# A change to a kernel

A Trainium2 kernel in Tile for eight cores. Each change is traced through the code before it is run; then its result is given, and at the end why.

## The inputs

From the reference program:

~~~python
D_MODEL = 1024
BATCH = 1
SEQ = 256
DEPTH = 2
CONV_DIM = D_MODEL // 2
CONV_WIDTH = 31
POOL_WINDOWS = (2, 4, 8, 16)
N_POOL_GROUPS = len(POOL_WINDOWS)
POOL_DIM = D_MODEL // 2
POOL_GROUP_DIM = POOL_DIM // N_POOL_GROUPS
POOL_GROUP_OUT = D_MODEL // N_POOL_GROUPS
IN_SPLITS = (CONV_DIM, 2 * CONV_DIM, 2 * CONV_DIM + POOL_DIM, 2 * CONV_DIM + POOL_DIM + D_MODEL)
IN_COLS = 2 * CONV_DIM + POOL_DIM + 2 * D_MODEL
D_FF = 2816
N_EXPERTS = 8
TOP_K = 2
D_FF_EXPERT = 3584
RMS_EPS = 1e-6
LN_EPS = 1e-5
kernel_name = "hybrid_conv_pool_gated_moe_trunk"
_drawn_inputs = setup_float32
def setup_float32(seed: int = 0) -> dict:
    key = jax.random.key(0)
    ks = iter(jax.random.split(key, 32))
    n_dense = (DEPTH + 1) // 2
    n_moe = DEPTH // 2
    f32 = jnp.float32
    def nrm(shape, scale):
        return jax.random.normal(next(ks), shape, f32) * scale
    def gain(shape):
        return 1.0 + 0.02 * jax.random.normal(next(ks), shape, f32)
    return {
        "x": nrm((BATCH, SEQ, D_MODEL), 1.0),
        "mix_norm": gain((DEPTH, D_MODEL)),
        "w_in": nrm((DEPTH, D_MODEL, IN_COLS), D_MODEL ** -0.5),
        "conv_dw": nrm((DEPTH, CONV_WIDTH, CONV_DIM), CONV_WIDTH ** -0.5),
        "conv_dw_b": nrm((DEPTH, CONV_DIM), 0.02),
        "conv_ln_g": gain((DEPTH, CONV_DIM)),
        "conv_ln_b": nrm((DEPTH, CONV_DIM), 0.02),
        "w_conv_out": nrm((DEPTH, CONV_DIM, D_MODEL), CONV_DIM ** -0.5),
        "w_pool": nrm((DEPTH, N_POOL_GROUPS, POOL_GROUP_DIM, POOL_GROUP_OUT), POOL_GROUP_DIM ** -0.5),
        "pool_scale": gain((DEPTH, D_MODEL)),
        "w_out": nrm((DEPTH, D_MODEL, D_MODEL), D_MODEL ** -0.5),
        "ffn_norm": gain((DEPTH, D_MODEL)),
        "dense_w_gate": nrm((n_dense, D_MODEL, D_FF), D_MODEL ** -0.5),
        "dense_w_up": nrm((n_dense, D_MODEL, D_FF), D_MODEL ** -0.5),
        "dense_w_down": nrm((n_dense, D_FF, D_MODEL), D_FF ** -0.5),
        "router_w": nrm((n_moe, D_MODEL, N_EXPERTS), D_MODEL ** -0.5),
        "moe_w_gate": nrm((n_moe, N_EXPERTS, D_MODEL, D_FF_EXPERT), D_MODEL ** -0.5),
        "moe_w_up": nrm((n_moe, N_EXPERTS, D_MODEL, D_FF_EXPERT), D_MODEL ** -0.5),
        "moe_w_down": nrm((n_moe, N_EXPERTS, D_FF_EXPERT, D_MODEL), D_FF_EXPERT ** -0.5),
        "final_norm": gain((D_MODEL,)),
    }
def setup_float32(seed=0):
    import zlib
    import numpy as np
    out = dict(_drawn_inputs(seed))
    spreads = {}
    factors = {}
    for name, (base, spread) in spreads.items():
        noise = np.random.default_rng([zlib.crc32(name.encode()), seed]).standard_normal(out[name].shape)
        drawn = base * np.exp(spread * noise) if base else spread * noise
        out[name] = __import__('jax').numpy.asarray(drawn.astype(out[name].dtype))
    for name, factor in factors.items():
        out[name] = (out[name] * factor).astype(out[name].dtype)
    return out
def setup_inputs():
    return {k: jnp.asarray(v).astype(jnp.bfloat16) for k, v in setup_float32(0).items()}
~~~

## The kernel

This version passes the check below. Parts that the changes do not touch are left out, as marked.

~~~python
import numpy as np
import ml_dtypes
from concourse import bass, mybir
BF = mybir.dt.bfloat16
F32 = mybir.dt.float32
I32 = mybir.dt.int32
AF = mybir.ActivationFunctionType
ALU = mybir.AluOpType
AX = mybir.AxisListType
T = 256
D = 1024
C = 96
FF = 3584
NFT = FF // 128
EIGHT = ("core_a", "core_b", "hbm")
GROUPS = [list(range(8))]
WINDOWS = (2, 4, 8, 16)
def input_shard_spec():
    return {
        "conv_dw": (None, None, EIGHT),
        "conv_dw_b": (None, EIGHT),
        "conv_ln_g": (None, EIGHT),
        "conv_ln_b": (None, EIGHT),
        "w_conv_out": (None, None, EIGHT),
        "w_pool": (None, ("core_a", "core_b"), None, "hbm"),
        "pool_scale": (None, EIGHT),
        "w_out": (None, None, EIGHT),
        "dense_w_gate": (None, None, EIGHT),
        "dense_w_up": (None, None, EIGHT),
        "dense_w_down": (None, None, EIGHT),
# ... lines 31 to 35 left out
CB = {}
CB_N = 0
def _tables():
# ... lines 39 to 62 left out
    t = np.arange(256)
    pcb = np.zeros((8, 128, 384), np.float32)
    pcf = np.zeros((8, 128, 16), np.float32)
    for c in range(8):
        w = WINDOWS[c // 2]
        d = t[None, :] - t[:, None]
        band = ((d >= 0) & (d < w)) / np.minimum(t + 1, w)[None, :] - (d == 0)
        pcb[c, :, 0:256] = band[0:128, :]
        pcb[c, :, 256:384] = band[128:, 128:]
        pcf[c, :, c] = 1.0
        pcf[c, :, 8:8 + c] = 1.0
    return cb, boff, cf, foff, pcb.astype(ml_dtypes.bfloat16), pcf
def kernel(tc, ins, outs):
    nc = tc.nc
# ... lines 77 to 83 left out
    V, A, PE, G = nc.vector, nc.scalar, nc.tensor, nc.gpsimd
# ... lines 85 to 88 left out
    const = es.enter_context(tc.sbuf_pool(name="const", bufs=1))
    late = es.enter_context(tc.sbuf_pool(name="late", bufs=1))
    work = es.enter_context(tc.sbuf_pool(name="work", bufs=2))
    ps = es.enter_context(tc.psum_pool(name="ps", bufs=6))
    psa = es.enter_context(tc.psum_pool(name="psa", bufs=2))
    gu = es.enter_context(tc.sbuf_pool(name="gu", bufs=1))
    def pst(name="pt"):
        return ps.tile([128, 512], F32, name=name, tag="ps")
    def psb(name="pb"):
        return ps.tile([128, 1024], BF, name=name, tag="ps")
    cb = const.tile([128, cb_np.shape[1]], BF, name="cb")
    cf = const.tile([128, cf_np.shape[1]], F32, name="cf")
    pcb = const.tile([128, 384], BF, name="pcb")
    pcf = const.tile([128, 16], F32, name="pcf")
    def B(n):
        o, w = boff[n]
        return cb[:, o:o + w]
    def Fc(n):
        o, w = foff[n]
        return cf[:, o:o + w]
# ... lines 109 to 111 left out
    early = early_cm.__enter__()
    def rsqrt(y, x, a):
        V.tensor_scalar(y.bitcast(I32), x.bitcast(I32), -0.5, float(0x5F375A86), ALU.mult, ALU.add)
        V.tensor_tensor(a, x, y, ALU.mult)
        V.tensor_tensor(a, a, y, ALU.mult)
        V.scalar_tensor_tensor(x, a, -10.0 / 3.0, a, ALU.add, ALU.mult)
        V.tensor_scalar(x, x, 0.375, 1.875, ALU.mult, ALU.add)
        V.tensor_tensor(y, y, x, ALU.mult)
    xt = early.tile([128, 3, D], BF, name="xt", tag="xt_wdd")
    for i in range(2):
        ld.dma_start(out=xt[:, i, :], in_=ins["x"][0, i * 128:(i + 1) * 128, :])
    A.dma_start(out=cb[:, 0:128], in_=cb_d[:, 0:128])
    xo = early.tile([128, 2, 128], BF, name="xo")
    rows = const.tile([16, 128], BF, name="rows")
    rowb = const.tile([24, 128], BF, name="rowb")
    dwr = const.tile([62, 128], BF, name="dwr")
    COL_MIX0, COL_MIX1, COL_FFN0, COL_FFN1 = 0, 8, 16, 24
    def dup(ap):
        return ap.unsqueeze(1).broadcast_to((ap.shape[0], 2, 64))
    A.dma_start(out=rows[:], in_=ins["mix_norm"][:, :].rearrange("l (k p) -> (l k) p", p=128))
    A.dma_start(out=dwr[:].rearrange("r (h c) -> r h c", h=2), in_=dup(ins["conv_dw"][:, :, :].rearrange("l k c -> (l k) c")))
    G.dma_start(out=rowb[0:16, :], in_=ins["ffn_norm"][:, :].rearrange("l (k p) -> (l k) p", p=128))
    G.dma_start(out=rowb[16:18, :], in_=ins["pool_scale"][:, :])
    for r, nm in ((18, "conv_dw_b"), (20, "conv_ln_g"), (22, "conv_ln_b")):
        G.dma_start(out=rowb[r:r + 2, :].rearrange("r (h c) -> r h c", h=2), in_=dup(ins[nm][:, :]))
    rw_b = const.tile([128, 8], BF, name="rw_b")
    G.dma_start(out=rw_b[:], in_=ins["router_w"][0, :, :])
    vf = const.tile([128, 40], F32, name="vf")
    dwf = const.tile([128, 62], F32, name="dwf")
    wi = ins["w_in"]
    def load_win1(pool):
        w = pool.tile([128, 8, 512], BF, name="win1", tag="win")
        wl = wi[1].rearrange("(k p) c -> p k c", p=128)
        for kk in (0, 4):
            k4 = slice(kk, kk + 4)
            q(w[:, k4, 0:64], wl[:, k4, bass.ds(pid * 64, 64)], 128)
            q(w[:, k4, 64:128], wl[:, k4, bass.ds(pid * 64 + 512, 64)], 128)
            q(w[:, k4, 128:256], wl[:, k4, bass.ds((pid // 2) * 128 + 1024, 128)], 256)
            q(w[:, k4, 256:384], wl[:, k4, bass.ds(pid * 128 + 1536, 128)], 256)
            q(w[:, k4, 384:512], wl[:, k4, bass.ds(pid * 128 + 2560, 128)], 256)
        return w
    def load_win(l, pool):
        w = pool.tile([128, 8, 512], BF, name=f"win{l}", tag="win")
        wl = wi[l].rearrange("(k p) c -> p k c", p=128)
        ld.dma_start(out=w[:, :, 0:64], in_=wl[:, :, bass.ds(pid * 64, 64)])
        ld.dma_start(out=w[:, :, 64:128], in_=wl[:, :, bass.ds(pid * 64 + 512, 64)])
        ld.dma_start(out=w[:, :, 128:256], in_=wl[:, :, bass.ds((pid // 2) * 128 + 1024, 128)])
        ld.dma_start(out=w[:, :, 256:384], in_=wl[:, :, bass.ds(pid * 128 + 1536, 128)])
        ld.dma_start(out=w[:, :, 384:512], in_=wl[:, :, bass.ds(pid * 128 + 2560, 128)])
        return w
    def load_rest(l, pool):
        wp = pool.tile([128, 128], BF, name=f"wp{l}")
        q(wp[:], ins["w_pool"][l, 0, :, :], 64)
        wc = pool.tile([64, 8, 128], BF, name=f"wc{l}")
        q(wc[:], ins["w_conv_out"][l].rearrange("(r p) c -> p r c", p=64), 256)
        wo = pool.tile([128, 8, 128], BF, name=f"wo{l}")
        q(wo[:], ins["w_out"][l].rearrange("(p k) c -> p k c", k=8), 256)
        return wp, wc, wo
    win = [load_win(0, early), None]
    queue = []
    def q(dst, src, kb):
        queue.append((dst, src, kb))
    def burst(inst, kb):
        first = inst
        while queue and kb > 0:
            d, sr, n = queue.pop(0)
            i = ld.dma_start(out=d, in_=sr)
            kb -= n
            if first is not None:
                tc.add_manual_dep(i.ins, first.ins.name, mybir.DependencyInfo(
                    mybir.DependencyClass.Sync, mybir.DependencyReason.DATA), reason="paced weight stream")
                first = None
# ... lines 184 to 189 left out
    wdg = early.tile([128, 8, 352], BF, name="wdg")
    for kk in range(0, 8, 2):
        q(wdg[:, kk:kk + 2, :], ins["dense_w_gate"][0].rearrange("(k p) c -> p k c", p=128)[:, kk:kk + 2, :], 176)
    STt = late.tile([128, 8, 4], F32, name="st")
    ST = [STt, STt]
    Yt = late.tile([64, 8, 2, 128], BF, name="y")
    Y = [Yt, Yt]
    Mt = late.tile([128, 8, T], BF, name="m")
    M = [Mt, Mt]
    Lp = Mt
    Xa = late.tile([128, 8, T], BF, name="x")
    Xb = Xa
    SSa = late.tile([128, 8, 2], F32, name="ss")
    SSb = SSa
    XT = Xa[:].rearrange("p r (i f) -> p r i f", i=2)
    ARt = gu.tile([128, 16, T], BF, name="ar", tag="moe_w_up6")
    AR = [Lp[:], ARt[:, 0:8, :], ARt[0:96, 8:16, :]]
    LG = late.tile([128, 8, 18], F32, name="lg")
    cc_cm = tc.collective(replica_groups=GROUPS, sems=15,
                          shared_outs=[t[:] for t in (STt, Yt, Mt, Xa, SSa, LG, ARt)])
    cc = cc_cm.__enter__()
    sem_i = [0]
    def bcast(dst, src, pat, kind="repeat", **kw):
        s = cc.sems[sem_i[0]]
        sem_i[0] += 1
        inc = cc.remote_dma_broadcast_einops(dst, src, remote_sem=s, **{kind: pat}, **kw)
        cc.wait_inc(s, inc, acquire=[dst])
    wsrc = const.tile([128, 256], BF, name="wsrc")
    V.memset(wsrc[:], 1.0)
    pwarm = psa.tile([128, 512], F32, name="pwarm", tag="psa")
    def warm(n):
        for _ in range(n):
            PE.matmul(pwarm[:, 0:256], wsrc[:, 0:128], wsrc[:], start=True, stop=True)
    warm(14)
    pv = psb("pv")
# ... lines 225 to 229 left out
    hT = early.tile([128, 8, T], BF, name="hT", tag="hT")
    ss0 = work.tile([128, 2], F32, name="ss0", bufs=1)
    hx_t = early.tile([128, 8, 352], BF, name="hx", tag="hx_wdu")
    hx = hx_t[:].rearrange("p k f -> p (k f)")[:, 0:D]
    for i in range(2):
        A.activation(hx, xt[:, i, :], AF.Square, accum_out=ss0[:, i:i + 1])
    for k in range(8):
        pt = psb()
        for i in range(2):
            PE.transpose(pt[:, i * 128:(i + 1) * 128], xt[:, i, k * 128:(k + 1) * 128], B("ident"))
        V.tensor_scalar(hT[:, k, :], pt[:, 0:T], vf[:, k:k + 1], None, ALU.mult)
    wdu = early.tile([128, 8, 352], BF, name="wdu", tag="hx_wdu")
    for kk in range(0, 8, 2):
        q(wdu[:, kk:kk + 2, :], ins["dense_w_up"][0].rearrange("(k p) c -> p k c", p=128)[:, kk:kk + 2, :], 176)
    wdd_t = early.tile([128, 3, D], BF, name="wdd", tag="xt_wdd")
    wdd = wdd_t[:].rearrange("p a b -> p (a b)")
# ... lines 246 to 253 left out
    gfin = const.tile([128, 256], BF, name="gfin")
# ... lines 255 to 258 left out
    def queue_gu(j):
        for nm, lst in (("moe_w_gate", wg_t), ("moe_w_up", wu_t)):
            t = gu.tile([128, 8, 512], BF, name=f"{nm}{j}", tag=f"{nm}{j}")
            src = ins[nm][0, 0].rearrange("(k p) c -> p k c", p=128)
            for kk in range(8):
                q(t[:, kk, :], src[:, kk, j * 512:(j + 1) * 512], 128)
            lst.append(t)
    for j in range(6):
        queue_gu(j)
    xres = const.tile([128, T], F32, name="xres0", tag="xres", bufs=2)
    gown = const.tile([128, 3], F32, name="gown")
    gtmp = const.tile([128, 8], F32, name="gtmp")
    g_mix1, g_ffn0, g_ffn1 = gown[:, 0:1], gown[:, 1:2], gown[:, 2:3]
    def prep_b():
        pv = psb("pv")
        PE.transpose(pv[:, 0:24], rowb[:], B("ident")[0:24, 0:24])
        V.tensor_copy(vf[:, 16:40], pv[:, 0:24])
    def prep_c():
        pt = psb("pxo")
        for i in range(2):
            PE.transpose(pt[:, i * 128:(i + 1) * 128], xo[:, i, :], B("ident"))
        V.tensor_copy(xres[:], pt[:, 0:T])
        for n, c0 in ((0, COL_MIX1), (1, COL_FFN0), (2, COL_FFN1)):
            V.tensor_tensor(gtmp[:], vf[:, c0:c0 + 8], pcf[:, 0:8], ALU.mult)
            V.tensor_reduce(gown[:, n:n + 1], gtmp[:], AX.X, ALU.add)
    dgs = {}
    def diag(l, ks, eng):
        if l not in dgs:
            dgs[l] = late.tile([128, 31, 128], BF, name="diag", tag="diag")
        for k in ks:
            s1 = dwf[:, l * 31 + k:l * 31 + k + 1]
            if eng is A:
                A.activation(dgs[l][:, k, :], B("ident"), AF.Copy, scale=s1)
            else:
                eng.tensor_scalar(dgs[l][:, k, :], B("ident"), s1, None, ALU.mult)
    o375 = const.tile([128, 128], F32, name="o375")
    G.memset(o375[:], 1.0)
    u2 = late.tile([128, 286], BF, name="u2", tag="u2")
    V.memset(u2[0:64, 0:30], 0.0)
    burst(None, 1150)
    def get_rstd(SS, fill=()):
        rr = work.tile([128, 8], F32, name="rr")
        if SS is None:
            ss = ss0[:]
        else:
            V.tensor_reduce(rr[:, 0:2], SS[:].rearrange("p r f -> p f r"), AX.X, ALU.add)
            ss = rr[:, 0:2]
        V.tensor_scalar(rr[:, 2:4], ss, 1.0 / D, 1e-6, ALU.mult, ALU.add)
        rt = work.tile([128, 2], F32, name="rt")
        rsqrt(rt[:], rr[:, 2:4], rr[:, 4:6])
        dr = work.tile([128, 2, 128], F32, name="dr", tag="f", bufs=4)
        pr = pst("pr")
        for i in range(2):
            V.tensor_scalar(dr[:, i, :], B("ident"), rt[:, i:i + 1], None, ALU.mult)
            PE.matmul(pr[:, i * 128:(i + 1) * 128], o375[:], dr[:, i, :], start=True, stop=True)
        rbc = work.tile([128, T], F32, name="rbc", bufs=1)
        A.activation(rbc[:], pr[:, 0:T], AF.Copy)
        return rbc, rt
    def mixer(l, X, SS):
        w = win[l]
        wp, wc, wo = rest[l]
        pab = pst("pab")
        for k in range(8):
            PE.matmul(pab[:, 0:T], w[:, k, 0:128], X[:, k, :], start=k == 0, stop=k == 7)
        if l == 0:
            diag(0, range(22, 31), G)
            diag(0, range(13, 22), A)
            diag(0, range(0, 6), V)
        rbc_t, rtok = get_rstd(SS)
        rbc = rbc_t[:]
        if l == 0:
            diag(0, range(6, 13), V)
        src = work.tile([128, T], F32, name="sab", tag="f", bufs=4)
        V.tensor_tensor(src[:], pab[:, 0:T], rbc, ALU.mult)
        th = work.tile([64, T], F32, name="th", tag="f", bufs=4)
        A.activation(th[:], src[64:128, 0:T], AF.Tanh, scale=0.5)
        V.scalar_tensor_tensor(u2[0:64, 30:286], th[:], 1.0, src[0:64, 0:T], ALU.add, ALU.mult)
        A.activation(u2[64:128, 0:158], u2[0:64, 128:286], AF.Copy)
        if l == 0:
            prep_b()
        dwb = vf[:, 34 + l:35 + l]
        def p_proj():
            pp = pst("pp")
            for i in range(2):
                for k in range(8):
                    PE.matmul(pp[:, i * 128:(i + 1) * 128], X[:, k, i * 128:(i + 1) * 128], w[:, k, 128:256],
                              start=k == 0, stop=k == 7)
            return pp
        def gates():
            pg = pst("pg")
            for q in range(2):
                for k in range(8):
                    PE.matmul(pg[:, q * T:(q + 1) * T], w[:, k, 256 + 128 * q:384 + 128 * q], X[:, k, :],
                              start=k == 0, stop=k == 7)
            return pg
        pp = p_proj()
        pg = gates() if l else None
        pk = work.tile([128, 2, 128], BF, name="pk", tag="h", bufs=6)
        sg = work.tile([128, 512], F32, name="sg", bufs=1)
        def gate_scale():
            for q in range(2):
                V.tensor_tensor(sg[:, q * T:(q + 1) * T], pg[:, q * T:(q + 1) * T], rbc, ALU.mult)
            A.activation(sg[:], sg[:], AF.Tanh, scale=0.5)
        pc = pst("pc")
        for k in range(31):
            PE.matmul(pc[:, 0:128], dgs[l][:, k, :], u2[:, k:k + 128], start=k == 0, stop=k == 30)
        for i in range(2):
            A.activation(pk[:, i, :], pp[:, i * 128:(i + 1) * 128], AF.Copy, scale=rtok[:, i:i + 1])
        if l:
            gate_scale()
        v16 = work.tile([128, 128], BF, name="v16", bufs=1)
        A.activation(v16[:], pc[:, 0:128], AF.Identity, bias=dwb)
        sq = work.tile([128, 128], BF, name="vsq", bufs=1)
        V.tensor_tensor(sq[:], v16[:], v16[:], ALU.mult)
        p2 = pst("p2")
        PE.matmul(p2[:, 0:2], v16[:], B("hsel"), start=True, stop=True)
        PE.matmul(p2[:, 2:4], sq[:], B("hsel"), start=True, stop=True)
        sts = work.tile([128, 4], F32, name="sts")
        ev = V.tensor_copy(sts[:], p2[:, 0:4])
        bcast(ST[l][:], sts[:], "R p f -> S p R f")
        burst(ev, (1000, 1100)[l])
        pvt = psa.tile([128, 1024], BF, name="pvt", tag="psa")
        PE.transpose(pvt[:, 0:128], v16[:], B("ident"))
        if l == 0:
            pg = gates()
        else:
            warm(18)
        pd = pst("pd")
        PE.matmul(pd[:, 0:256], pk[:, 0, :], pcb[:, 0:256], start=True, stop=False)
        PE.matmul(pd[:, 128:256], pk[:, 1, :], pcb[:, 256:384], start=False, stop=True)
        dts = work.tile([128, T], BF, name="dts", tag="h", bufs=6)
        A.activation(dts[:], pd[:, 0:T], AF.Copy)
        py = pst("py")
        PE.matmul(py[:, 0:T], wp[:], dts[:], start=True, stop=True)
        S4 = work.tile([128, 16], F32, name="S4", bufs=1)
        V.tensor_reduce(S4[:, 0:4], ST[l][:].rearrange("p r f -> p f r"), AX.X, ALU.add)
        mu, va, rs, sa = S4[:, 0:2], S4[:, 4:6], S4[:, 6:8], S4[:, 8:10]
        V.scalar_tensor_tensor(va, mu, -1.0, mu, ALU.mult, ALU.mult)
        V.tensor_tensor(va, S4[:, 2:4], va, ALU.add)
        V.tensor_scalar(va, va, 0.0, 1e-5, ALU.max, ALU.add)
        rsqrt(rs, va, sa)
        zt = work.tile([128, 128], BF, name="zt", bufs=1)
        for h in range(2):
            V.tensor_scalar(zt[:, 64 * h:64 * h + 64], pvt[:, 64 * h:64 * h + 64], S4[:, h:h + 1], S4[:, 6 + h:7 + h],
                            ALU.subtract, ALU.mult)
        pz = psb("pz")
        PE.transpose(pz[:, 0:128], zt[:], B("ident"))
        ys = work.tile([128, 128], BF, name="ys", bufs=1)
        ev = A.activation(ys[:], pz[:, 0:128], AF.Silu, scale=vf[:, 36 + l:37 + l], bias=vf[:, 38 + l:39 + l])
        bcast(Y[l][:], ys[:], "R (h c) t -> S c R h t", sizes=dict(h=2))
        burst(ev, (850, 850)[l])
        warm(18)
        if l == 0:
            gate_scale()
        V.tensor_scalar(sg[:], sg[:], 0.5, 0.5, ALU.mult, ALU.add)
        if l == 0:
            prep_c()
        tp = work.tile([128, T], F32, name="tp", bufs=1)
        V.scalar_tensor_tensor(tp[:], py[:, 0:T], vf[:, 32 + l:33 + l], sg[:, T:2 * T], ALU.mult, ALU.mult)
        pyc = pst("pyc")
        for r in range(8):
            PE.matmul(pyc[:, 0:T], wc[:, r, :], Y[l][:, r, :, :], start=r == 0, stop=r == 7)
        m1 = work.tile([128, T], F32, name="m1", tag="f", bufs=4)
        V.tensor_tensor(m1[:], pyc[:, 0:T], sg[:, 0:T], ALU.mult)
        ms = work.tile([128, T], BF, name="ms", tag="h", bufs=6)
        ev = V.tensor_tensor(ms[:], m1[:], tp[:], ALU.add)
        bcast(M[l][:], ms[:], "R (a k) t -> S (R a) k t", sizes=dict(k=8))
        burst(ev, (800, 800)[l])
        warm(18)
        if l == 0:
            diag(1, range(0, 12), V)
        px = pst("px")
        for r in range(8):
            PE.matmul(px[:, 0:T], wo[:, r, :], M[l][:, r, :], start=r == 0, stop=r == 7)
        return px
    def send_x(delta, xold, g, X, SS, nm, kb):
        xrg = work.tile([128, T], F32, name="xrg", tag="f", bufs=4)
        V.tensor_scalar(xrg[:], xold[:], g, None, ALU.mult)
        xg = work.tile([128, T], BF, name="xg", tag="h", bufs=6)
        V.scalar_tensor_tensor(xg[:], delta, g, xrg[:], ALU.mult, ALU.add)
        bcast(X[:], xg[:], "R p f -> S p R f")
        xnew = const.tile([128, T], F32, name=nm, tag="xres", bufs=2)
        V.tensor_tensor(xnew[:], delta, xold[:], ALU.add)
        sq = work.tile([128, T], BF, name="sq", tag="h", bufs=6)
        A.activation(sq[:], xnew[:], AF.Square)
        p1 = pst("p1")
        for i in range(2):
            PE.matmul(p1[:, i:i + 1], sq[:, i * 128:(i + 1) * 128], B("ones")[:, 0:1], start=True, stop=True)
        s1 = work.tile([128, 2], F32, name="s1")
        ev = V.tensor_copy(s1[:], p1[:, 0:2])
        bcast(SS[:], s1[:], "R p f -> S p R f")
        burst(ev, kb)
        warm(16)
        return xnew
    px = mixer(0, hT, None)
    xres1 = send_x(px[:, 0:T], xres, g_ffn0, Xa, SSa, "xres1", 4300)
    act = early.tile([128, 3, T], BF, name="act")
    pgu = []
    def wcol(w, k, m):
        return w[:, k, 0:256].rearrange("p (c s) -> p s c", s=2)[:, m, :] if m < 2 else w[:, k, 256:352]
    for m in range(3):
        n = 128 if m < 2 else 96
        pgt = pst("pgt")
        pgu.append(pgt)
        for i, w in enumerate((wdg, wdu)):
            for k in range(8):
                PE.matmul(pgt[0:n, i * T:(i + 1) * T], wcol(w, k, m), Xa[:, k, :], start=k == 0, stop=k == 7)
        if m == 0:
            rbc, _ = get_rstd(SSa)
    for m in range(3):
        n = 128 if m < 2 else 96
        gt = work.tile([128, 2, T], BF, name="gt", tag="f", bufs=4)
        V.tensor_tensor(gt[0:n], pgu[m][0:n].rearrange("p (i t) -> p i t", i=2),
                        rbc[0:n].unsqueeze(1).broadcast_to((n, 2, T)), ALU.mult)
        sl = work.tile([128, T], BF, name="sl", tag="h", bufs=6)
        A.activation(sl[0:n], gt[0:n, 0, :], AF.Silu)
        ev = V.tensor_tensor(act[0:n, m, :], sl[0:n], gt[0:n, 1, :], ALU.mult)
        bcast(AR[m], act[0:n, m, :], "R p f -> S p R f")
    burst(ev, 800)
    diag(1, range(12, 31), V)
    warm(6)
    pl = pst("pl")
    for m in range(3):
        for r in range(8):
            n = 128 if m < 2 else 96
            PE.matmul(pl[:, 0:T], wdd01[:, r, m, :] if m < 2 else wdd2[0:96, r, :], AR[m][:, r, :],
                      start=m + r == 0, stop=m + r == 9)
    xres2 = send_x(pl[:, 0:T], xres1, g_mix1, Xb, SSb, "xres2", 3200)
    xres2g = const.tile([128, T], F32, name="xres2g")
    G.tensor_scalar(xres2g[:], xres2[:], g_ffn1, None, ALU.mult)
    early_cm.__exit__(None, None, None)
    queue_gu(6)
    dn = es.enter_context(tc.sbuf_pool(name="dn", bufs=1, reuse_waits="tile"))
    wd_t = [None] * 7
    src = ins["moe_w_down"][0, 0].rearrange("(k p) c -> p k c", p=128)
    late_dn = [(4, "moe_w_gate0"), (5, "moe_w_up0"), (6, "moe_w_gate1")]
    for j in range(4):
        wd_t[j] = dn.tile([128, 4, D], BF, name=f"wdn{j}")
    def load_dn(js, h):
        for j in js:
            for kk in range(4):
                q(wd_t[j][:, kk, h * 512:h * 512 + 512], src[:, 4 * j + kk, h * 512:h * 512 + 512], 128)
    load_dn(range(4), 0)
    px = mixer(1, Xb, SSb)
    xg = work.tile([128, T], F32, name="xgf", tag="f", bufs=4)
    V.scalar_tensor_tensor(xg[:], px[:, 0:T], g_ffn1, xres2g[:], ALU.mult, ALU.add)
    xhi = work.tile([128, T], BF, name="xhi", tag="h", bufs=6)
    A.activation(xhi[:], xg[:], AF.Copy)
    x32 = const.tile([128, T], F32, name="xres3", tag="xres", bufs=2)
    V.tensor_tensor(x32[:], px[:, 0:T], xres2[:], ALU.add)
    xlo = work.tile([128, T], BF, name="xlo", tag="h", bufs=6)
    V.tensor_tensor(xlo[:], xg[:], xhi[:], ALU.subtract)
    sq32 = work.tile([128, T], BF, name="sqb", tag="h", bufs=6)
# ... lines 512 to 522 left out
    lgs = work.tile([128, 18], F32, name="lgs")
    ev = V.tensor_copy(lgs[:], plg[:, 0:18])
    bcast(LG[:], lgs[:], "R p f -> S p R f")
    xts = work.tile([128, 2, 128], BF, name="xts", tag="h", bufs=6)
    A.activation(xts[:], ptx[:, 0:256].rearrange("p (i f) -> p i f", i=2), AF.Copy)
    bcast(XT, xts[:], "R p i f -> S p R i f")
    g1 = late.tile([128, 8, 512], BF, name="g1", tag="win")
    part = g1[:, 0:4, :].rearrange("p (h i) f -> p h i f", h=2)
    pext = g1[:, 4:8, :].rearrange("p (h i) f -> p h i f", h=2)
    xbp = work.tile([128, 2, 128], BF, name="xbp", tag="h", bufs=6)
# ... lines 533 to 536 left out
    xtu = work.tile([128, 2, 128], BF, name="xtu", tag="h", bufs=6)
# ... lines 538 to 546 left out
    L = work.tile([128, 18], F32, name="L", bufs=1)
    V.tensor_reduce(L[:], LG[:].rearrange("p r f -> p f r"), AX.X, ALU.add)
    L3 = L[:].rearrange("p (i e) -> p i e", i=2)
    rt = const.tile([128, 2], F32, name="rtm")
    rx = work.tile([128, 4], F32, name="rx4")
    lo = work.tile([128, 2], F32, name="lo")
    t8 = work.tile([128, 2, 8], F32, name="t8")
    rank = work.tile([128, 2], F32, name="rank")
# ... lines 555 to 562 left out
    mkb = work.tile([128, 2], BF, name="mkb")
# ... lines 564 to 570 left out
    mr = const.tile([128, 2], F32, name="mr")
    V.scalar_tensor_tensor(mr[:], rank[:], 1.5, rt[:], ALU.is_lt, ALU.mult)
    pos = const.tile([128, 2], F32, name="pos")
    V.tensor_copy(pos[:], ppos[:, 0:2])
    cnti = const.tile([1, 1], I32, name="cnti")
    V.tensor_copy(cnti[:], ppos[0:1, 4:5])
    g2 = late.tile([128, 31, 128], BF, name="g2", tag="diag")
# ... lines 578 to 580 left out
    yo_t = late.tile([128, 512], BF, name="yo")
    yo = yo_t
    hgs = [late.tile([128, 4, C], BF, name=f"hg{q}") for q in range(2)]
    class HG:
        def __getitem__(self, ix):
            return hgs[ix[1] // 4][:, ix[1] % 4, :]
    hg = HG()
    def load_late_dn():
        for j, tg in late_dn:
            t = gu.tile([128, 8, 512], BF, name=f"wdn{j}", tag=tg)
            wd_t[j] = t[:].rearrange("p (a b) f -> p a (b f)", a=4)
        load_dn((4, 5, 6), 0)
        load_dn(range(7), 1)
        burst(None, 1 << 20)
    wcb = const.tile([128, 2], F32, name="wcb")
    def combine_weight():
        m8 = work.tile([128, 2, 8], F32, name="m8", bufs=1)
        for i in range(2):
            V.max(m8[:, i, :], L3[:, i, 0:8])
        dl = work.tile([128, 2], F32, name="dl")
        V.tensor_tensor(dl[:], lo[:], m8[:, :, 0], ALU.subtract)
        V.tensor_tensor(wcb[:], lo[:], m8[:, :, 1], ALU.subtract)
        V.tensor_tensor(dl[:], dl[:], wcb[:], ALU.add)
        V.tensor_tensor(dl[:], dl[:], rt[:], ALU.mult)
        A.activation(wcb[:], dl[:], AF.Tanh, scale=0.5)
        V.tensor_scalar(wcb[:], wcb[:], 0.5, 0.5, ALU.mult, ALU.add)
        V.scalar_tensor_tensor(wcb[:], rank[:], 1.5, wcb[:], ALU.is_lt, ALU.mult)
    def moe_pass(base, first):
        S = work.tile([128, 2, C], BF, name="S", tag="h", bufs=6)
# ... lines 610 to 621 left out
        Sw = work.tile([128, 2, C], BF, name="Sw", tag="h", bufs=6)
        pp = psa.tile([128, 1024], BF, name="pP", tag="psa")
        P = work.tile([128, 2, 128], BF, name="P", bufs=1)
        def scatter_matrix():
            if first:
                combine_weight()
            for i in range(2):
                V.tensor_scalar(Sw[:, i, :], B("iota")[:, base:base + C], pos[:, i:i + 1], wcb[:, i:i + 1],
                                ALU.is_equal, ALU.mult)
        def scatter_matrix_2():
            for i in range(2):
                PE.transpose(pp[0:C, i * 128:(i + 1) * 128], Sw[:, i, :], B("ident"))
            V.tensor_copy(P[0:C].rearrange("c i (s p) -> c i s p", s=8),
                          pp[0:C, 0:256].rearrange("c (s i p) -> c i s p", s=8, i=2))
        for m in range(NFT):
# ... lines 637 to 642 left out
            sm = work.tile([128, C], F32, name="sm")
# ... lines 644 to 653 left out
    def overflow_pass():
# ... lines 655 to 657 left out
        S = t4[:, 0:2 * N2].rearrange("p (i c) -> p i c", i=2)
        Sw = t4[:, 2 * N2:4 * N2].rearrange("p (i c) -> p i c", i=2)
        P = t4[:, 4 * N2:4 * N2 + 512].rearrange("p (u i t) -> p u i t", u=2, i=2)
# ... lines 661 to 682 left out
        with tc.For_i(0, 7, name="slots") as j:
# ... lines 684 to 686 left out
            for m in range(4):
# ... lines 688 to 693 left out
                sm = work.tile([128, N2], F32, name="sm2", tag="f", bufs=4)
                A.activation(sm[:], pm[:, 0:N2], AF.Silu)
                V.tensor_tensor(a2[:, m, :], sm[:], pm[:, N2:2 * N2], ALU.mult)
            for h in range(2):
                for u in range(2):
                    pe = psa.tile([128, 512], F32, name="pe2", tag="psa")
# ... lines 700 to 714 left out
    LFt = gu.tile([128, 8, 512], BF, name="lf", tag="moe_w_up1")
    LF = [LFt[:, 2 * h:2 * h + 2, :] for h in range(2)]
    OF = gu.tile([128, 8, 256], BF, name="of", tag="moe_w_gate2")
    A.preload_act_table_set("sqrt_and_others")
    epsf = const.tile([128, 1], F32, name="epsf")
    V.memset(epsf[:], 1e-6)
    with tc.collective(replica_groups=GROUPS, sems=3, shared_outs=[LFt[:], OF[:]]) as c2:
        pf = pst("pf")
        for h in range(2):
            hs = slice(512 * h, 512 * h + 512)
            pe = psa.tile([128, 512], F32, name="pe", tag="psa")
# ... lines 726 to 746 left out
        sqf = work.tile([128, 256], BF, name="sqf", bufs=1)
        sf = work.tile([128, 1], F32, name="sf")
# ... lines 749 to 751 left out
        rf = work.tile([128, 2], F32, name="rf")
        A.activation(rf[:, 0:1], pq[:, 0:1], AF.Sqrt, bias=epsf[:])
        V.reciprocal(rf[:, 1:2], rf[:, 0:1])
        of = work.tile([128, 256], BF, name="ofs", bufs=1)
# ... lines 756 to 763 left out
~~~

## The check

Each version is built for the chip and then run in the instruction-level simulator with its race detector on. The run must end, and the outputs must be finite and agree with the reference within bounds. A version can fail by a data race, a semaphore race, a deadlock, NaN or inf, wrong values, a read of memory that it has not written, or a refusal by the build. The simulator fills memory that was never written with NaN and refuses most reads of bytes that still belong to an earlier tile. Tile gives a tile its slot at its first write; tiles of one tag take their slots in the order in which the code first writes them, while other ready work may be reordered; a deadlock over slots is found when the kernel is built.

## Change 1, to the kernel above

~~~diff
--- before.py
+++ after.py
@@ -19,8 +19,6 @@
     return {
         "conv_dw": (None, None, EIGHT),
         "conv_dw_b": (None, EIGHT),
-        "conv_ln_g": (None, EIGHT),
-        "conv_ln_b": (None, EIGHT),
         "w_conv_out": (None, None, EIGHT),
         "w_pool": (None, ("core_a", "core_b"), None, "hbm"),
         "pool_scale": (None, EIGHT),
@@ -66,7 +64,7 @@
     for c in range(8):
         w = WINDOWS[c // 2]
         d = t[None, :] - t[:, None]
-        band = ((d >= 0) & (d < w)) / np.minimum(t + 1, w)[None, :] - (d == 0)
+        band = 0.375 * (((d >= 0) & (d < w)) / np.minimum(t + 1, w)[None, :] - (d == 0))
         pcb[c, :, 0:256] = band[0:128, :]
         pcb[c, :, 256:384] = band[128:, 128:]
         pcf[c, :, c] = 1.0
@@ -117,13 +115,29 @@
         V.scalar_tensor_tensor(x, a, -10.0 / 3.0, a, ALU.add, ALU.mult)
         V.tensor_scalar(x, x, 0.375, 1.875, ALU.mult, ALU.add)
         V.tensor_tensor(y, y, x, ALU.mult)
+    def rsqrt_f(y, x, a, fill=()):
+        fill = list(fill)
+        def f():
+            if fill:
+                fill.pop(0)()
+        V.tensor_scalar(y.bitcast(I32), x.bitcast(I32), -0.5, float(0x5F375A86), ALU.mult, ALU.add)
+        f()
+        V.tensor_tensor(a, x, y, ALU.mult)
+        f()
+        V.tensor_tensor(a, a, y, ALU.mult)
+        f()
+        V.scalar_tensor_tensor(x, a, -10.0 / 3.0, a, ALU.add, ALU.mult)
+        f()
+        V.scalar_tensor_tensor(y, x, 5.0, y, ALU.add, ALU.mult)
+        while fill:
+            f()
     xt = early.tile([128, 3, D], BF, name="xt", tag="xt_wdd")
     for i in range(2):
         ld.dma_start(out=xt[:, i, :], in_=ins["x"][0, i * 128:(i + 1) * 128, :])
     A.dma_start(out=cb[:, 0:128], in_=cb_d[:, 0:128])
     xo = early.tile([128, 2, 128], BF, name="xo")
     rows = const.tile([16, 128], BF, name="rows")
-    rowb = const.tile([24, 128], BF, name="rowb")
+    rowb = const.tile([36, 128], BF, name="rowb")
     dwr = const.tile([62, 128], BF, name="dwr")
     COL_MIX0, COL_MIX1, COL_FFN0, COL_FFN1 = 0, 8, 16, 24
     def dup(ap):
@@ -132,11 +146,12 @@
     A.dma_start(out=dwr[:].rearrange("r (h c) -> r h c", h=2), in_=dup(ins["conv_dw"][:, :, :].rearrange("l k c -> (l k) c")))
     G.dma_start(out=rowb[0:16, :], in_=ins["ffn_norm"][:, :].rearrange("l (k p) -> (l k) p", p=128))
     G.dma_start(out=rowb[16:18, :], in_=ins["pool_scale"][:, :])
-    for r, nm in ((18, "conv_dw_b"), (20, "conv_ln_g"), (22, "conv_ln_b")):
-        G.dma_start(out=rowb[r:r + 2, :].rearrange("r (h c) -> r h c", h=2), in_=dup(ins[nm][:, :]))
+    G.dma_start(out=rowb[18:20, :].rearrange("r (h c) -> r h c", h=2), in_=dup(ins["conv_dw_b"][:, :]))
+    for r, nm in ((20, "conv_ln_g"), (28, "conv_ln_b")):
+        G.dma_start(out=rowb[r:r + 8, :], in_=ins[nm][:, :].rearrange("l (j p) -> (l j) p", p=128))
     rw_b = const.tile([128, 8], BF, name="rw_b")
     G.dma_start(out=rw_b[:], in_=ins["router_w"][0, :, :])
-    vf = const.tile([128, 40], F32, name="vf")
+    vf = const.tile([128, 52], F32, name="vf")
     dwf = const.tile([128, 62], F32, name="dwf")
     wi = ins["w_in"]
     def load_win1(pool):
@@ -162,8 +177,8 @@
     def load_rest(l, pool):
         wp = pool.tile([128, 128], BF, name=f"wp{l}")
         q(wp[:], ins["w_pool"][l, 0, :, :], 64)
-        wc = pool.tile([64, 8, 128], BF, name=f"wc{l}")
-        q(wc[:], ins["w_conv_out"][l].rearrange("(r p) c -> p r c", p=64), 256)
+        wc = pool.tile([128, 4, 128], BF, name=f"wc{l}")
+        q(wc[:], ins["w_conv_out"][l].rearrange("(j p) c -> p j c", p=128), 256)
         wo = pool.tile([128, 8, 128], BF, name=f"wo{l}")
         q(wo[:], ins["w_out"][l].rearrange("(p k) c -> p k c", k=8), 256)
         return wp, wc, wo
@@ -192,8 +207,7 @@
         q(wdg[:, kk:kk + 2, :], ins["dense_w_gate"][0].rearrange("(k p) c -> p k c", p=128)[:, kk:kk + 2, :], 176)
     STt = late.tile([128, 8, 4], F32, name="st")
     ST = [STt, STt]
-    Yt = late.tile([64, 8, 2, 128], BF, name="y")
-    Y = [Yt, Yt]
+    VTt = late.tile([128, 2, 8, 64], BF, name="vt")
     Mt = late.tile([128, 8, T], BF, name="m")
     M = [Mt, Mt]
     Lp = Mt
@@ -206,7 +220,7 @@
     AR = [Lp[:], ARt[:, 0:8, :], ARt[0:96, 8:16, :]]
     LG = late.tile([128, 8, 18], F32, name="lg")
     cc_cm = tc.collective(replica_groups=GROUPS, sems=15,
-                          shared_outs=[t[:] for t in (STt, Yt, Mt, Xa, SSa, LG, ARt)])
+                          shared_outs=[t[:] for t in (STt, VTt, Mt, Xa, SSa, LG, ARt)])
     cc = cc_cm.__enter__()
     sem_i = [0]
     def bcast(dst, src, pat, kind="repeat", **kw):
@@ -233,11 +247,18 @@
     hx = hx_t[:].rearrange("p k f -> p (k f)")[:, 0:D]
     for i in range(2):
         A.activation(hx, xt[:, i, :], AF.Square, accum_out=ss0[:, i:i + 1])
+    pts = []
     for k in range(8):
         pt = psb()
         for i in range(2):
             PE.transpose(pt[:, i * 128:(i + 1) * 128], xt[:, i, k * 128:(k + 1) * 128], B("ident"))
-        V.tensor_scalar(hT[:, k, :], pt[:, 0:T], vf[:, k:k + 1], None, ALU.mult)
+        pts.append(pt)
+        if k in (3, 5, 7):
+            A.activation(hT[:, k, :], pt[:, 0:T], AF.Copy, scale=vf[:, k:k + 1])
+        elif k < 3:
+            V.tensor_scalar(hT[:, k, :], pt[:, 0:T], vf[:, k:k + 1], None, ALU.mult)
+    def ht(k):
+        V.tensor_scalar(hT[:, k, :], pts[k][:, 0:T], vf[:, k:k + 1], None, ALU.mult)
     wdu = early.tile([128, 8, 352], BF, name="wdu", tag="hx_wdu")
     for kk in range(0, 8, 2):
         q(wdu[:, kk:kk + 2, :], ins["dense_w_up"][0].rearrange("(k p) c -> p k c", p=128)[:, kk:kk + 2, :], 176)
@@ -271,8 +292,8 @@
     g_mix1, g_ffn0, g_ffn1 = gown[:, 0:1], gown[:, 1:2], gown[:, 2:3]
     def prep_b():
         pv = psb("pv")
-        PE.transpose(pv[:, 0:24], rowb[:], B("ident")[0:24, 0:24])
-        V.tensor_copy(vf[:, 16:40], pv[:, 0:24])
+        PE.transpose(pv[:, 0:36], rowb[:], B("ident")[0:36, 0:36])
+        V.tensor_copy(vf[:, 16:52], pv[:, 0:36])
     def prep_c():
         pt = psb("pxo")
         for i in range(2):
@@ -292,20 +313,22 @@
             else:
                 eng.tensor_scalar(dgs[l][:, k, :], B("ident"), s1, None, ALU.mult)
     o375 = const.tile([128, 128], F32, name="o375")
-    G.memset(o375[:], 1.0)
+    G.memset(o375[:], 0.375)
+    n375 = const.tile([128, 128], BF, name="n375")
+    G.memset(n375[:], -0.375)
     u2 = late.tile([128, 286], BF, name="u2", tag="u2")
     V.memset(u2[0:64, 0:30], 0.0)
     burst(None, 1150)
-    def get_rstd(SS, fill=()):
+    def get_rstd(SS, fill=(), before_pe=None):
         rr = work.tile([128, 8], F32, name="rr")
         if SS is None:
-            ss = ss0[:]
+            V.tensor_scalar(rr[:, 2:4], ss0[:], 1.0 / D, 1e-6, ALU.mult, ALU.add)
         else:
-            V.tensor_reduce(rr[:, 0:2], SS[:].rearrange("p r f -> p f r"), AX.X, ALU.add)
-            ss = rr[:, 0:2]
-        V.tensor_scalar(rr[:, 2:4], ss, 1.0 / D, 1e-6, ALU.mult, ALU.add)
+            V.tensor_reduce(rr[:, 2:4], SS[:].rearrange("p r f -> p f r"), AX.X, ALU.add)
         rt = work.tile([128, 2], F32, name="rt")
-        rsqrt(rt[:], rr[:, 2:4], rr[:, 4:6])
+        rsqrt_f(rt[:], rr[:, 2:4], rr[:, 4:6], fill)
+        if before_pe is not None:
+            before_pe()
         dr = work.tile([128, 2, 128], F32, name="dr", tag="f", bufs=4)
         pr = pst("pr")
         for i in range(2):
@@ -314,29 +337,10 @@
         rbc = work.tile([128, T], F32, name="rbc", bufs=1)
         A.activation(rbc[:], pr[:, 0:T], AF.Copy)
         return rbc, rt
+    xrg_a = []
     def mixer(l, X, SS):
         w = win[l]
         wp, wc, wo = rest[l]
-        pab = pst("pab")
-        for k in range(8):
-            PE.matmul(pab[:, 0:T], w[:, k, 0:128], X[:, k, :], start=k == 0, stop=k == 7)
-        if l == 0:
-            diag(0, range(22, 31), G)
-            diag(0, range(13, 22), A)
-            diag(0, range(0, 6), V)
-        rbc_t, rtok = get_rstd(SS)
-        rbc = rbc_t[:]
-        if l == 0:
-            diag(0, range(6, 13), V)
-        src = work.tile([128, T], F32, name="sab", tag="f", bufs=4)
-        V.tensor_tensor(src[:], pab[:, 0:T], rbc, ALU.mult)
-        th = work.tile([64, T], F32, name="th", tag="f", bufs=4)
-        A.activation(th[:], src[64:128, 0:T], AF.Tanh, scale=0.5)
-        V.scalar_tensor_tensor(u2[0:64, 30:286], th[:], 1.0, src[0:64, 0:T], ALU.add, ALU.mult)
-        A.activation(u2[64:128, 0:158], u2[0:64, 128:286], AF.Copy)
-        if l == 0:
-            prep_b()
-        dwb = vf[:, 34 + l:35 + l]
         def p_proj():
             pp = pst("pp")
             for i in range(2):
@@ -344,96 +348,134 @@
                     PE.matmul(pp[:, i * 128:(i + 1) * 128], X[:, k, i * 128:(i + 1) * 128], w[:, k, 128:256],
                               start=k == 0, stop=k == 7)
             return pp
-        def gates():
-            pg = pst("pg")
-            for q in range(2):
+        def gates(qs):
+            for q in qs:
                 for k in range(8):
                     PE.matmul(pg[:, q * T:(q + 1) * T], w[:, k, 256 + 128 * q:384 + 128 * q], X[:, k, :],
                               start=k == 0, stop=k == 7)
-            return pg
-        pp = p_proj()
-        pg = gates() if l else None
+        def gate_scale(q):
+            V.tensor_tensor(sg[:, q * T:(q + 1) * T], pg[:, q * T:(q + 1) * T], rbc, ALU.mult)
+            A.activation(sg[:, q * T:(q + 1) * T], sg[:, q * T:(q + 1) * T], AF.Tanh, scale=0.5)
+        pab = pst("pab")
+        def ab():
+            for k in range(8):
+                PE.matmul(pab[:, 0:T], w[:, k, 0:128], X[:, k, :], start=k == 0, stop=k == 7)
+        if l == 0:
+            diag(0, range(23, 31), G)
+            diag(0, range(13, 18), A)
+            rbc_t, rtok = get_rstd(None, [lambda: ht(4), lambda: ht(6), lambda: diag(0, range(0, 1), V),
+                                          lambda: diag(0, range(1, 2), V)], ab)
+            diag(0, range(2, 5), V)
+            pp = None
+        else:
+            ab()
+            pp = p_proj()
+            rbc_t, rtok = get_rstd(SS)
+        rbc = rbc_t[:]
+        sg = work.tile([128, 512], F32, name="sg", bufs=1)
         pk = work.tile([128, 2, 128], BF, name="pk", tag="h", bufs=6)
-        sg = work.tile([128, 512], F32, name="sg", bufs=1)
-        def gate_scale():
-            for q in range(2):
-                V.tensor_tensor(sg[:, q * T:(q + 1) * T], pg[:, q * T:(q + 1) * T], rbc, ALU.mult)
-            A.activation(sg[:], sg[:], AF.Tanh, scale=0.5)
+        src = work.tile([128, T], F32, name="sab", tag="f", bufs=4)
+        V.tensor_tensor(src[:], pab[:, 0:T], rbc, ALU.mult)
+        th = work.tile([64, T], F32, name="th", tag="f", bufs=4)
+        A.activation(th[:], src[64:128, 0:T], AF.Tanh, scale=0.5)
+        if l == 0:
+            diag(0, range(5, 7), V)
+        V.scalar_tensor_tensor(u2[0:64, 30:158], th[:, 0:128], 1.0, src[0:64, 0:128], ALU.add, ALU.mult)
+        V.scalar_tensor_tensor(u2[64:128, 0:158], th[:, 98:256], 1.0, src[0:64, 98:256], ALU.add, ALU.mult)
+        if l == 0:
+            diag(0, range(18, 23), A)
+            diag(0, range(7, 13), V)
+            prep_b()
+            pp = p_proj()
+        dwb = vf[:, 34 + l:35 + l]
+        pg = pst("pg")
+        if l:
+            gates((0,))
         pc = pst("pc")
         for k in range(31):
             PE.matmul(pc[:, 0:128], dgs[l][:, k, :], u2[:, k:k + 128], start=k == 0, stop=k == 30)
-        for i in range(2):
-            A.activation(pk[:, i, :], pp[:, i * 128:(i + 1) * 128], AF.Copy, scale=rtok[:, i:i + 1])
         if l:
-            gate_scale()
+            gate_scale(0)
         v16 = work.tile([128, 128], BF, name="v16", bufs=1)
-        A.activation(v16[:], pc[:, 0:128], AF.Identity, bias=dwb)
+        V.tensor_scalar(v16[:], pc[:, 0:128], dwb, None, ALU.add)
         sq = work.tile([128, 128], BF, name="vsq", bufs=1)
-        V.tensor_tensor(sq[:], v16[:], v16[:], ALU.mult)
+        A.activation(sq[:], pc[:, 0:128], AF.Square, bias=dwb)
+        pvt = psa.tile([128, 1024], BF, name="pvt", tag="psa")
+        PE.transpose(pvt[:, 0:128], v16[:], B("ident"))
         p2 = pst("p2")
         PE.matmul(p2[:, 0:2], v16[:], B("hsel"), start=True, stop=True)
         PE.matmul(p2[:, 2:4], sq[:], B("hsel"), start=True, stop=True)
+        vts = work.tile([128, 128], BF, name="vts", bufs=1)
+        V.tensor_copy(vts[:], pvt[:, 0:128])
+        bcast(VTt[:], vts[:].rearrange("p (h c) -> p h c", h=2), "R p h c -> S p h R c")
         sts = work.tile([128, 4], F32, name="sts")
         ev = V.tensor_copy(sts[:], p2[:, 0:4])
         bcast(ST[l][:], sts[:], "R p f -> S p R f")
         burst(ev, (1000, 1100)[l])
-        pvt = psa.tile([128, 1024], BF, name="pvt", tag="psa")
-        PE.transpose(pvt[:, 0:128], v16[:], B("ident"))
-        if l == 0:
-            pg = gates()
-        else:
-            warm(18)
+        for i in range(2):
+            A.activation(pk[:, i, :], pp[:, i * 128:(i + 1) * 128], AF.Copy, scale=rtok[:, i:i + 1])
+        gates((1,) if l else (0, 1))
         pd = pst("pd")
         PE.matmul(pd[:, 0:256], pk[:, 0, :], pcb[:, 0:256], start=True, stop=False)
         PE.matmul(pd[:, 128:256], pk[:, 1, :], pcb[:, 256:384], start=False, stop=True)
+        if l == 0:
+            gate_scale(0)
+        gate_scale(1)
         dts = work.tile([128, T], BF, name="dts", tag="h", bufs=6)
         A.activation(dts[:], pd[:, 0:T], AF.Copy)
         py = pst("py")
         PE.matmul(py[:, 0:T], wp[:], dts[:], start=True, stop=True)
+        warm(4)
         S4 = work.tile([128, 16], F32, name="S4", bufs=1)
         V.tensor_reduce(S4[:, 0:4], ST[l][:].rearrange("p r f -> p f r"), AX.X, ALU.add)
         mu, va, rs, sa = S4[:, 0:2], S4[:, 4:6], S4[:, 6:8], S4[:, 8:10]
         V.scalar_tensor_tensor(va, mu, -1.0, mu, ALU.mult, ALU.mult)
         V.tensor_tensor(va, S4[:, 2:4], va, ALU.add)
         V.tensor_scalar(va, va, 0.0, 1e-5, ALU.max, ALU.add)
-        rsqrt(rs, va, sa)
-        zt = work.tile([128, 128], BF, name="zt", bufs=1)
+        rsqrt_f(rs, va, sa)
+        dl = work.tile([128, 4, 128], BF, name="dl4", bufs=1)
         for h in range(2):
-            V.tensor_scalar(zt[:, 64 * h:64 * h + 64], pvt[:, 64 * h:64 * h + 64], S4[:, h:h + 1], S4[:, 6 + h:7 + h],
-                            ALU.subtract, ALU.mult)
-        pz = psb("pz")
-        PE.transpose(pz[:, 0:128], zt[:], B("ident"))
-        ys = work.tile([128, 128], BF, name="ys", bufs=1)
-        ev = A.activation(ys[:], pz[:, 0:128], AF.Silu, scale=vf[:, 36 + l:37 + l], bias=vf[:, 38 + l:39 + l])
-        bcast(Y[l][:], ys[:], "R (h c) t -> S c R h t", sizes=dict(h=2))
-        burst(ev, (850, 850)[l])
-        warm(18)
-        if l == 0:
-            gate_scale()
+            V.tensor_scalar(dl[:, 2 + h, :], B("ident"), S4[:, h:h + 1], S4[:, 6 + h:7 + h], ALU.mult, ALU.mult)
+        for h in range(2):
+            V.tensor_scalar(dl[:, h, :], B("ident"), S4[:, 6 + h:7 + h], 0.375, ALU.mult, ALU.mult)
+        ys = work.tile([128, 4, T], BF, name="ys", bufs=1)
+        pyc = pst("pyc")
+        pz = None
+        for j in range(4):
+            if j % 2 == 0:
+                pz = pst("pz")
+            o = (j % 2) * T
+            PE.matmul(pz[:, o:o + T], n375[:], dl[:, 2:4, :], start=True, stop=False)
+            for h in range(2):
+                PE.matmul(pz[:, o + h * 128:o + h * 128 + 128], VTt[:, h, 2 * j:2 * j + 2, :], dl[:, h, :],
+                          start=False, stop=h == 1)
+            A.activation(ys[:, j, :], pz[:, o:o + T], AF.Silu, scale=vf[:, 36 + 4 * l + j:37 + 4 * l + j],
+                         bias=vf[:, 44 + 4 * l + j:45 + 4 * l + j])
+        for j in range(4):
+            PE.matmul(pyc[:, 0:T], wc[:, j, :], ys[:, j, :], start=j == 0, stop=j == 3)
         V.tensor_scalar(sg[:], sg[:], 0.5, 0.5, ALU.mult, ALU.add)
-        if l == 0:
-            prep_c()
         tp = work.tile([128, T], F32, name="tp", bufs=1)
         V.scalar_tensor_tensor(tp[:], py[:, 0:T], vf[:, 32 + l:33 + l], sg[:, T:2 * T], ALU.mult, ALU.mult)
-        pyc = pst("pyc")
-        for r in range(8):
-            PE.matmul(pyc[:, 0:T], wc[:, r, :], Y[l][:, r, :, :], start=r == 0, stop=r == 7)
         m1 = work.tile([128, T], F32, name="m1", tag="f", bufs=4)
         V.tensor_tensor(m1[:], pyc[:, 0:T], sg[:, 0:T], ALU.mult)
         ms = work.tile([128, T], BF, name="ms", tag="h", bufs=6)
         ev = V.tensor_tensor(ms[:], m1[:], tp[:], ALU.add)
         bcast(M[l][:], ms[:], "R (a k) t -> S (R a) k t", sizes=dict(k=8))
         burst(ev, (800, 800)[l])
-        warm(18)
+        warm(14)
         if l == 0:
-            diag(1, range(0, 12), V)
+            prep_c()
+            xrg_a.append(pre_x(xres, g_ffn0))
+            diag(1, range(0, 10), V)
         px = pst("px")
         for r in range(8):
             PE.matmul(px[:, 0:T], wo[:, r, :], M[l][:, r, :], start=r == 0, stop=r == 7)
         return px
-    def send_x(delta, xold, g, X, SS, nm, kb):
-        xrg = work.tile([128, T], F32, name="xrg", tag="f", bufs=4)
+    def pre_x(xold, g):
+        xrg = work.tile([128, T], F32, name="xrg", bufs=1)
         V.tensor_scalar(xrg[:], xold[:], g, None, ALU.mult)
+        return xrg
+    def send_x(delta, xold, xrg, g, X, SS, nm, kb):
         xg = work.tile([128, T], BF, name="xg", tag="h", bufs=6)
         V.scalar_tensor_tensor(xg[:], delta, g, xrg[:], ALU.mult, ALU.add)
         bcast(X[:], xg[:], "R p f -> S p R f")
@@ -441,17 +483,18 @@
         V.tensor_tensor(xnew[:], delta, xold[:], ALU.add)
         sq = work.tile([128, T], BF, name="sq", tag="h", bufs=6)
         A.activation(sq[:], xnew[:], AF.Square)
+        warm(5)
         p1 = pst("p1")
         for i in range(2):
             PE.matmul(p1[:, i:i + 1], sq[:, i * 128:(i + 1) * 128], B("ones")[:, 0:1], start=True, stop=True)
         s1 = work.tile([128, 2], F32, name="s1")
-        ev = V.tensor_copy(s1[:], p1[:, 0:2])
+        ev = V.tensor_scalar(s1[:], p1[:, 0:2], 1.0 / D, 1e-6 / 8, ALU.mult, ALU.add)
         bcast(SS[:], s1[:], "R p f -> S p R f")
         burst(ev, kb)
-        warm(16)
+        warm(4)
         return xnew
     px = mixer(0, hT, None)
-    xres1 = send_x(px[:, 0:T], xres, g_ffn0, Xa, SSa, "xres1", 4300)
+    xres1 = send_x(px[:, 0:T], xres, xrg_a[0], g_ffn0, Xa, SSa, "xres1", 1950)
     act = early.tile([128, 3, T], BF, name="act")
     pgu = []
     def wcol(w, k, m):
@@ -467,15 +510,15 @@
             rbc, _ = get_rstd(SSa)
     for m in range(3):
         n = 128 if m < 2 else 96
-        gt = work.tile([128, 2, T], BF, name="gt", tag="f", bufs=4)
-        V.tensor_tensor(gt[0:n], pgu[m][0:n].rearrange("p (i t) -> p i t", i=2),
-                        rbc[0:n].unsqueeze(1).broadcast_to((n, 2, T)), ALU.mult)
-        sl = work.tile([128, T], BF, name="sl", tag="h", bufs=6)
-        A.activation(sl[0:n], gt[0:n, 0, :], AF.Silu)
-        ev = V.tensor_tensor(act[0:n, m, :], sl[0:n], gt[0:n, 1, :], ALU.mult)
+        gt = work.tile([128, T], F32, name="gt", tag="f", bufs=4)
+        V.tensor_tensor(gt[0:n], pgu[m][0:n, 0:T], rbc[0:n], ALU.mult)
+        A.activation(gt[0:n], gt[0:n], AF.Silu)
+        V.tensor_tensor(gt[0:n], gt[0:n], rbc[0:n], ALU.mult)
+        ev = V.tensor_tensor(act[0:n, m, :], pgu[m][0:n, T:2 * T], gt[0:n], ALU.mult)
         bcast(AR[m], act[0:n, m, :], "R p f -> S p R f")
+    xrg_b = pre_x(xres1, g_mix1)
     burst(ev, 800)
-    diag(1, range(12, 31), V)
+    diag(1, range(10, 31), V)
     warm(6)
     pl = pst("pl")
     for m in range(3):
@@ -483,7 +526,7 @@
             n = 128 if m < 2 else 96
             PE.matmul(pl[:, 0:T], wdd01[:, r, m, :] if m < 2 else wdd2[0:96, r, :], AR[m][:, r, :],
                       start=m + r == 0, stop=m + r == 9)
-    xres2 = send_x(pl[:, 0:T], xres1, g_mix1, Xb, SSb, "xres2", 3200)
+    xres2 = send_x(pl[:, 0:T], xres1, xrg_b, g_mix1, Xb, SSb, "xres2", 2900)
     xres2g = const.tile([128, T], F32, name="xres2g")
     G.tensor_scalar(xres2g[:], xres2[:], g_ffn1, None, ALU.mult)
     early_cm.__exit__(None, None, None)
~~~

### Trace

1. The diff, hunk by hunk.
 - `input_shard_spec`: the two `conv_ln` entries go.
 - `band`: multiplied by 0.375.
 - `rsqrt_f`: new, with `fill` callbacks.
 - `rowb` has 36 rows, `vf` 52 columns; LN gains go to rows 20–27 and biases to 28–35.
 - `wc` becomes `[128, 4, 128]`; `Yt` gives way to `VTt [128, 2, 8, 64]`.
 - `hT`: k=3,5,7 on ScalarE, k=4,6 deferred to `ht`.
 - `prep_b`: 36 columns. `o375` = 0.375, new `n375` = -0.375.
 - `get_rstd`: no scaling for a given `SS`, plus `before_pe`.
 - `mixer`: reordered; `v16.T` is broadcast, LN and SiLU done for all channels on each core.
 - `send_x`: `pre_x` split off (`xrg`, bufs=1), `s1` prescaled, smaller bursts.
 - Dense FFN: `gt` is F32.

2. `rsqrt_f` scaling. The old tail gave y·(0.375x+1.875) = 0.375·y·(x+5); the new one `V.scalar_tensor_tensor(y, x, 5.0, y, ALU.add, ALU.mult)` gives y·(x+5), so the result is r/0.375. Does every user put the factor back?
 - `rbc` is `o375` (0.375) times the diagonal: r.
 - `pk` uses `rtok` = r/0.375 and meets `pcb`, now 0.375·band: correct.
 - In the LN, `dl[:, h, :]` multiplies by 0.375, and `dl[:, 2 + h, :]` = mu·rs/0.375 meets `n375`: -mu·rs.
 The old `rsqrt` stays for hidden callers. A hidden use of `o375` cannot be excluded.

3. Sum of squares. `s1` = p1/1024 + 1e-6/8; eight cores sum to mean + 1e-6, what `rsqrt_f` expects. For `SS is None`, `ss0` is scaled locally. `rr[:, 2:4]` and `rr[:, 4:6]` are the only columns read, and each is written first.

4. `vf` columns. Rows 0–15 land at 16–31, `pool_scale` at 32–33, `conv_dw_b` at 34–35, gains at 36–43, biases at 44–51. Reads: `34 + l`, `36 + 4*l + j`, `44 + 4*l + j`; for l=1, j=3 these are 35, 43 and 51, the last column. The source `"l (j p) -> (l j) p"` needs an unsharded [2,512] array, hence the removed spec entries; part of the spec is unseen, but `w_in` is likewise read whole by core-dependent slices.

5. First mixer: is every part of `hT` written before `ab`? k=0,1,2 go on VectorE, 3,5,7 on ScalarE. `rsqrt_f` calls `f()` four times and the list has four entries: `ht(4)`, `ht(6)`, two diagonals. `before_pe()` follows, so all eight are written before `ab` in code. PSUM: the eight `pt` tiles share six slots; the seventh and eighth need slots from k=0,1, whose readers are already in code and independent. Holding 4 and 6 until `ht` leaves four slots, and `pab` is first written after `ht`. No cycle.

6. Diagonals for l=0: 0, 1, 2–4, 5–6, 7–12, 13–17, 18–22, 23–30; all 31, before `pc`. For l=1: 0–9 and 10–30. Complete.

7. `u2`. The convolution reads columns k..k+127 for k=0..30, so 0..157. Upper half: tokens 98..255 at columns 0..157, the same as the former copy of `u2[0:64, 128:286]`. Lower half: memset 0..29 plus tokens 0..127 at 30..157. Columns 158.. are unwritten; does anything read them? At k=30 the slice ends at 158, so no. Both inputs of the second `scalar_tensor_tensor` start at partition 0; only the output starts at 64. The Trainium skill's hang condition concerns two SBUF inputs in different quadrants, which this is not.

8. LN by matmul. `vts` is [t, (h c)]; `"R p h c -> S p h R c"` puts core R's 64 channels at `VTt[t, h, R, c]`. `VTt[:, h, 2 * j:2 * j + 2, :]` is 128 contiguous columns, channel 128j + p, matching `"(j p) c -> p j c"` of `wc` and the gain rows. For j=0: the start matmul covers columns 0–255, h=0 adds to 0–127, h=1 to 128–255. For j=1 the start clears the bits of the whole 2 KiB bank; does that spoil j=0? The Trainium skill's PSUM page says only bits are cleared, not data, and matmuls complete in program order, so the finished group j=0 keeps its sums. j=2,3 use a second `pz`. The stop flag covering only the second half resembles the printed `pd` group, and `last_mm` has no effect on hardware. A three-dimensional stationary operand is new, but it is contiguous and steps one row in dim 0.

9. PSUM slots in `mixer(1)`, by first write: pab, pp, pr, pg, pc, p2, pd, py, pz, pz, pyc, px. Each has readers that do not wait on a later tile. At `pyc` the live ones are at most py, two pz and pyc, with `pg` already read by `gate_scale(1)`. `psa` holds `pwarm` and `pvt`. In layer 0 `pg` is first written after `p2`; still no cycle.

10. Semaphores. Each mixer broadcasts VT, ST, M: 6; `send_x` 4; AR 3; LG and XT 2. Total 15, equal to `sems=15`. Can a fast core overwrite a slow core's `VTt` in layer 1? The slow core's layer-0 reads feed `pz`, `ys`, `pyc` and `ms`; the fast one needs that core's M broadcast before layer 1. The same chain covers `ST`, and `VTt` is in `shared_outs`.

11. Bursts: can a weight be read before its DMA is issued? Paced so far: 1150+1000+800 = 2950 before `send_x`, 4900 after, 5700 before `pl`, 8600 before `mixer(1)`. Early weights: rest 576, wdg 704, wdu 704, wdd 896, rest 576, win1 2048 = 5504, if the unseen lines queue win1 and the rests ahead of `queue_gu`. Dense needs 1984, `pl` 2880, mixer 1 5504: all covered. By the end of mixer 1 the total is 10500 instead of 14850. The MoE weights through j=5 end near 17900, so the earlier total also fell short and hidden lines issue the remainder; `ev` of the `lgs` copy is consumed there. `load_late_dn` drains the queue. The hidden amount stays unknown.

12. Other tiles. `xrg` has one slot: `xrg_b` is written after `send_x` reads `xrg_a`. `prep_c` writes `xres` and `gown` before `pre_x(xres, g_ffn0)`. `pre_x` is defined before the mixer runs. The dense product is silu(g·r)·r·u, unchanged, with one PSUM input per VectorE instruction. Squares taken from fp32 rather than rounded `v16` shift variance slightly.

13. Space per partition: late -2048, `wc` -1024 twice, `work` about +3840 (ys, dl4, xrg), const about +300. The net is near zero while `early` is open; the absolute total cannot be formed from printed lines.

14. Weighing. No printed line gives a certain fault. The riskiest new access is the read of `VTt` written by peers, closed by the layer-0 M exchange and by `cc.wait_inc(..., acquire=[dst])`. Remaining doubts are the smaller bursts against hidden lines, and space. The forecast is that the version passes.

Verdict before the run: it passes the check (chance of passing: 74 in 100).

### Result

The version passed the check.

## Why change 1 passed

A near version read memory that it had not written, or went out of bounds:

~~~text
concourse.bass_interp.WorkerFailure: Worker process crashed during simulation: 1 (exit code 1), 2 (exit code 1), 3 (exit code 1), 4 (exit code 1), 5 (exit code 1), 6 (exit code 1), 7 (exit code 1), 8 (exit code 1)
Worker 1 raised RuntimeError: Attempt to read data for sbuf tensor hT_196 (id: 31) accessed memory that's uninitialized
(The other workers' errors are in this exception's `raised`, and on stderr.)
~~~

From that version to this one:

~~~diff
--- before.py
+++ after.py
@@ -358,14 +358,16 @@
             A.activation(sg[:, q * T:(q + 1) * T], sg[:, q * T:(q + 1) * T], AF.Tanh, scale=0.5)
         pab = pst("pab")
-        for k in range(8):
-            PE.matmul(pab[:, 0:T], w[:, k, 0:128], X[:, k, :], start=k == 0, stop=k == 7)
+        def ab():
+            for k in range(8):
+                PE.matmul(pab[:, 0:T], w[:, k, 0:128], X[:, k, :], start=k == 0, stop=k == 7)
         if l == 0:
             diag(0, range(23, 31), G)
             diag(0, range(13, 18), A)
             rbc_t, rtok = get_rstd(None, [lambda: ht(4), lambda: ht(6), lambda: diag(0, range(0, 1), V),
-                                          lambda: diag(0, range(1, 2), V)])
+                                          lambda: diag(0, range(1, 2), V)], ab)
             diag(0, range(2, 5), V)
             pp = None
         else:
+            ab()
             pp = p_proj()
             rbc_t, rtok = get_rstd(SS)
~~~

The place where the near version broke is the deferred part of `hT`. The set-up loop writes slices 0 to 2 on VectorE and 3, 5, 7 on ScalarE. Slices 4 and 6 wait for `ht(4)` and `ht(6)`, which run only as `fill` callbacks inside `rsqrt_f`, which `get_rstd` calls. The loop over `PE.matmul(pab[:, 0:T], w[:, k, 0:128], X[:, k, :], ...)` reads all eight slices, and in layer 0 `X` is `hT`.

The near version ran that loop directly, before its call of `get_rstd`. At k=4 it read a slice whose write came later in the code. A dependency tracker fed in code order can only put such a write after the read, so the read meets bytes never written. The message fits: it names `hT_196` and "uninitialized". It does not name the slice; 4 is likely the first.

This version wraps the loop in `ab` and passes it as `before_pe`. In `get_rstd`, `rsqrt_f(rt[:], rr[:, 2:4], rr[:, 4:6], fill)` comes first and pops both callbacks; `before_pe()` follows. Layer 1 calls `ab()` at once, which is sound because `Xb` arrives whole by broadcast. The rule, that a read must follow its write in the code, is shown by the two versions and the message.

The trace in hindsight. The forecast was right. Step 5 decided it: it counted four `f()` calls against four callbacks and placed `before_pe()` after them, exactly the order that the near version lacked. Step 14 nevertheless named the read of `VTt` as the riskiest access; the near version's run points to `hT` instead.

One sentence of step 9 is false: it says that each PSUM tile's readers do not wait on a later tile, but the reader of `pab` multiplies by `rbc`, which comes from `pr`, a tile first written after `pab`. It does no harm, because `pr` comes only two first writes after `pab` in layer 1 and the pool has six slots. The sums in steps 10, 11 and 13 recount: 15 broadcasts; 2950, 4900, 5700, 8600 and 10500; a net growth of about 48 bytes.

Step 11 rested on left-out lines for the queue order, for the load of `wdd` and for the use of the `lgs` copy's `ev`. Step 13 lacked the total. The pass settles for this check that the smaller bursts and the space suffice; a chip was not run.

To carry over. When slices of a tile are written through deferred callbacks, find where each callback is popped and check that every reader of the whole tile stands after that point in the code.
